# A change to a kernel

A Trainium2 kernel in Tile for eight cores. Each change is traced through the code before it is run; then its result is given, and at the end why.

## The inputs

From the reference program:

~~~python
D_MODEL = 1024
BATCH = 1
SEQ = 1024
DEPTH = 1
CHUNK = 64
HEAD_DIM = 64
RWKV_WIDTH = D_MODEL // 2
ATT_WIDTH = D_MODEL - RWKV_WIDTH
MIX_WIDTH = RWKV_WIDTH + ATT_WIDTH
RWKV_HEADS = RWKV_WIDTH // HEAD_DIM
ATT_HEADS = ATT_WIDTH // HEAD_DIM
KV_HEADS = 2
GROUP = ATT_HEADS // KV_HEADS
KV_WIDTH = KV_HEADS * HEAD_DIM
WINDOW = 128
WINDOW_CHUNKS = WINDOW // CHUNK
DECAY_LORA = 32
ICLR_LORA = 32
VALUE_LORA = 32
GATE_LORA = 96
D_FF = 2816
CONV_WIDTH = 3
N_ATT_COLS = ATT_WIDTH + 2 * KV_WIDTH
N_RWKV_COLS0 = 3 * RWKV_WIDTH + DECAY_LORA + ICLR_LORA + GATE_LORA
N_RWKV_COLS = N_RWKV_COLS0 + VALUE_LORA
N_IN0 = N_ATT_COLS + N_RWKV_COLS0
N_IN = N_ATT_COLS + N_RWKV_COLS
RMS_EPS = 1e-6
LNX_EPS = 64e-5
NEG_INF = -1e30
kernel_name = "hybrid_rwkv7_swa_sink_convffn_adaln"
~~~

The reference program's inputs, by name, type and shape, before any split over the cores:

~~~text
x: bfloat16 [1, 1024, 1024]
c: bfloat16 [1, 1024]
ada_w: bfloat16 [1, 1024, 6144]
ada_b: bfloat16 [1, 6144]
norm_mix_g: bfloat16 [1, 1024]
norm_ffn_g: bfloat16 [1, 1024]
w_in0: bfloat16 [1024, 2464]
w_in: bfloat16 [0, 1024, 2496]
shift_mu0: bfloat16 [1696]
shift_mu: bfloat16 [0, 1728]
rwkv_w0: bfloat16 [1, 512]
rwkv_w_up: bfloat16 [1, 32, 512]
rwkv_a0: bfloat16 [1, 512]
rwkv_a_up: bfloat16 [1, 32, 512]
rwkv_v0: bfloat16 [0, 512]
rwkv_v_up: bfloat16 [0, 32, 512]
rwkv_g_up: bfloat16 [1, 96, 512]
rwkv_k_k: bfloat16 [1, 512]
rwkv_k_a: bfloat16 [1, 512]
rwkv_r_k: bfloat16 [1, 8, 64]
rwkv_lnx_g: bfloat16 [1, 512]
rwkv_lnx_b: bfloat16 [1, 512]
attn_q_gain: bfloat16 [1, 64]
attn_k_gain: bfloat16 [1, 64]
attn_sinks: bfloat16 [1, 8]
w_out: bfloat16 [1, 1024, 1024]
ffn_w_up: bfloat16 [1, 1024, 5632]
ffn_conv_w: bfloat16 [1, 3, 5632]
ffn_conv_b: bfloat16 [1, 5632]
ffn_w_down: bfloat16 [1, 2816, 1024]
~~~

## The kernel

This version passes the check below. Parts that the changes do not touch are left out, as marked.

~~~python
import math
import ml_dtypes
import numpy as np
import concourse.bass as bass
import concourse.tile as tile
from concourse import mybir
from concourse.libnrt import logical_to_physical_core_id
from concourse.replica_groups import PhysicalAddress, get_dma_mask_from_physical
BF = mybir.dt.bfloat16
F32 = mybir.dt.float32
U8 = mybir.dt.uint8
ACT = mybir.ActivationFunctionType
OP = mybir.AluOpType
GROUPS = [list(range(8))]
E05 = math.exp(-0.5)
REF = 32.0 * E05
NEG = -1e30
def input_shard_spec():
    s = ("core_a", "core_b", "hbm")
    return {
        "x": (None, s, None),
        "ada_w": (None, None, s),
# ... lines 23 to 54 left out
def kernel(tc, ins, outs):
    nc = tc.nc
    V, A, G, T, SP = nc.vector, nc.scalar, nc.gpsimd, nc.tensor, nc.sync
# ... lines 58 to 66 left out
    with es:
# ... lines 68 to 70 left out
        def after(a, b, kind=mybir.DependencyClass.Sync):
            tc.add_manual_dep(a.ins, b.ins.name, mybir.DependencyInfo(kind, mybir.DependencyReason.DATA), reason="order")
        NOSYNC = mybir.DependencyClass.NoSync
        def bank(dt=F32):
            return ps.tile([128, 512 if dt == F32 else 1024], dt, name="b", tag="b")
        def abank(dt=F32):
            return ps.tile([128, 512 if dt == F32 else 1024], dt, name="a", tag="a", bufs=2)
        def cbank(dt=F32):
            return ps.tile([128, 512 if dt == F32 else 1024], dt, name="c", tag="c", bufs=1)
        def gbank(dt=F32):
            return ps.tile([128, 512 if dt == F32 else 1024], dt, name="g", tag="g", bufs=1)
        p1 = tc.sbuf_pool(name="p1", bufs=1)
        p1p = p1.__enter__()
        pe = tc.sbuf_pool(name="pe", bufs=1, side="right")
        pep = pe.__enter__()
        adaw = pep.tile([128, 8, 768], BF, name="adaw")
        wr = pep.tile([128, 8, 3, 64], BF, name="wr")
        xall = pep.tile([128, 4, 8, 256], BF, name="xall")
        xs = pep.tile([128, 1024], BF, name="xs")
        xsT = pep.tile([128, 8, 128], BF, name="xsT")
        junk = pep.tile([128, 1024], BF, name="junk")
        wl = pep.tile([128, 8, 160], BF, name="wl")
        hown = pep.tile([128, 8, 192], BF, name="hown")
        wa = pep.tile([128, 8, 768], BF, name="wa")
        hT = pep.tile([128, 8, 1088], BF, name="hT")
        xo = p1p.tile([128, 1024], BF, name="xo")
        SP.dma_start(out=xo[:], in_=x[0])
        A.preload_act_table_set("natural_log_exp_and_others")
        crow = p1p.tile([16, 128], BF, name="crow")
# ... lines 100 to 102 left out
        cons = keep.tile([128, 576], BF, name="cons")
        A.dma_start(out=cons[:], in_=cst_d[:])
        adab = p1p.tile([6, 128], BF, name="adab")
# ... lines 106 to 110 left out
        def load_wr(m):
            return SP.dma_start(out=wr[:, :, m, :], in_=wv[:, :, bass.ds(pid * 64 + (768 + 512 * m), 64)])
        load_wr(1)
        NR = 8
        prow = p1p.tile([NR, 128], BF, name="prow")
        V.memset(prow[:], 0.0)
        def dup(eng, row, ap, prow=prow):
            return eng.dma_start(out=prow[row:row + 1, :].rearrange("o (t c) -> o t c", t=2),
                          in_=ap.unsqueeze(0).unsqueeze(0).to_broadcast([1, 2, 64]))
        mu = ins["shift_mu0"]
        R_W0, R_A0, R_KK, R_MR, R_MK, R_MV, R_ML, R_MG = range(8)
        R_KA, R_RK, R_LG, R_LB, R_QG, R_KG = range(6)
        prow2 = p1p.tile([6, 128], BF, name="prow2")
# ... lines 124 to 126 left out
        G.dma_start(out=prow[R_MG:R_MG + 1, 0:96], in_=mu[1600:1696].unsqueeze(0))
        for r, src in ((R_KA, ins["rwkv_k_a"][0, :]), (R_RK, ins["rwkv_r_k"][0, 0, :]), (R_LG, ins["rwkv_lnx_g"][0, :]),
                       (R_LB, ins["rwkv_lnx_b"][0, :]), (R_QG, ins["attn_q_gain"][0, :]), (R_KG, ins["attn_k_gain"][0, :])):
            dup(SP, r, src, prow2)
        lup = p1p.tile([128, 2, 64], BF, name="lup")
# ... lines 132 to 142 left out
        ident32 = keep.tile([128, 128], F32, name="ident32")
        V.tensor_copy(out=ident32[:], in_=ident)
        refp = keep.tile([128, 5], F32, name="refp")
        for i, val in enumerate((REF, -REF, 64e-5, 1e-6, 1.0)):
            G.memset(refp[:, i:i + 1], val)
        wb = cbank()
        def warm(n, behind=None):
            for i in range(n):
                t = T.matmul(wb[:], ident, cons[:, 0:512], start=True, stop=True)
                if behind is not None and i == 0:
                    after(t, behind, NOSYNC)
            return t
        pb = abank(BF)
        T.transpose(pb[:, 0:16], crow[:], ident[0:16, 0:16])
        cT = keep.tile([128, 16], F32, name="cT")
        V.tensor_copy(out=cT[:], in_=pb[:, 0:16])
        cth = p1p.tile([128, 8], F32, name="cth")
        A.activation(out=cth[:], in_=cT[:, 0:8], func=ACT.Exp, scale=-1.0)
        V.tensor_scalar(out=cth[:], in0=cth[:], scalar1=1.0, scalar2=None, op0=OP.add)
        V.reciprocal(out=cth[:], in_=cth[:])
        csil = p1p.tile([128, 8], BF, name="csil")
        V.tensor_tensor(out=csil[:], in0=cth[:], in1=cT[:, 0:8], op=OP.mult)
        ss = p1p.tile([128, 1], F32, name="ss")
# ... lines 166 to 168 left out
        V.tensor_scalar(out=xs[:], in0=xo[:], scalar1=ss[:, 0:1], scalar2=None, op0=OP.mult)
# ... lines 170 to 172 left out
        V.tensor_copy(out=xsT[:], in_=pt[:].rearrange("p (k t) -> p k t", k=8))
        xoT = keep.tile([128, 8, 130], F32, name="xoT")
# ... lines 175 to 184 left out
        m6 = p1p.tile([128, 6], F32, name="m6")
        V.tensor_copy(out=m6[:], in_=pa[:, 0:6])
        pa2 = abank()
        w1_ = warm(7, T.transpose(pa2[0:6, 0:128], m6[:], ident32[:]))
        m6r = keep.tile([6, 128], F32, name="m6r")
# ... lines 190 to 192 left out
        prm = keep.tile([128, 32], F32, name="prm")
        V.tensor_copy(out=prm[:, 0:NR], in_=pp[:, 0:NR])
        def P(i):
            return prm[:, i:i + 1]
        V.tensor_scalar(out=prm[:, 16:21], in0=prm[:, R_MR:R_MG + 1], scalar1=-1.0, scalar2=1.0, op0=OP.mult, op1=OP.add)
        M1 = {R_MR: 16, R_MK: 17, R_MV: 18, R_ML: 19, R_MG: 20}
        V.tensor_scalar(out=prm[:, 21:23], in0=prm[:, R_W0:R_A0 + 1], scalar1=0.5, scalar2=None, op0=OP.mult)
        HW0, HA0 = P(21), P(22)
        mall = keep.tile([48, 128], F32, name="mall")
        with tc.collective(replica_groups=GROUPS, shared_outs=[mall[:], xall[:]], sems=5) as cc:
            def gather(q):
                return cc.remote_dma_broadcast_einops(xall[:, q], xsT[:, 2 * q:2 * q + 2, :].rearrange("p k t -> p (k t)"),
                                                      remote_sem=cc.sems[q], repeat="R p f -> S p R f")
# ... lines 206 to 215 left out
        mod = keep.tile([128, 48], F32, name="mod")
        modi = V.tensor_copy(out=mod[:], in_=pm[:, 0:48])
        SH1, SC1, G1, SH2, SC2, G2 = [mod[:, 8 * s:8 * s + 8] for s in range(6)]
        gs1 = keep.tile([128, 8], F32, name="gs1")
        V.scalar_tensor_tensor(out=gs1[:], in0=SC1, scalar=1.0, in1=cT[:, 8:16], op0=OP.add, op1=OP.mult)
# ... lines 221 to 231 left out
        msk = p1p.tile([128, 1024], U8, name="msk")
# ... lines 233 to 235 left out
        gup = p1p.tile([96, 64], BF, name="gup")
        late.append(SP.dma_start(out=gup[:], in_=ins["rwkv_g_up"][0]))
        amk = p1p.tile([128, 192], BF, name="amk")
        late.append(SP.dma_start(out=amk[:], in_=am_d[bass.ds(pid, 1), :, :].rearrange("o p c -> p (o c)")))
        snk = p1p.tile([128, 8], BF, name="snk")
        late.append(SP.dma_start(out=snk[:], in_=ins["attn_sinks"][0, :].partition_broadcast(128)))
        wout = wp.tile([128, 8, 1024], BF, name="wout")
        late.append(SP.dma_start(out=wout[:], in_=ins["w_out"][0].rearrange("(k p) n -> p k n", p=128)))
        flg = keep.tile([128, 1], F32, name="flg")
        late.append(SP.dma_start(out=flg[:], in_=fl_d[bass.ds(pid, 1), :, :].rearrange("o p c -> p (o c)")))
        cw = ins["ffn_conv_w"]
        frow = keep.tile([128, 2, 128], BF, name="frow")
# ... lines 248 to 252 left out
        g2row = keep.tile([8, 128], BF, name="g2row")
# ... lines 254 to 258 left out
        after(V.tensor_copy(out=lup[64:128], in_=lup[0:64]), htm[0], NOSYNC)
        rset = p1p.tile([128, 512], BF, name="rset")
        G.memset(rset[:], 1.0)
        G.memset(rset[:].rearrange("p (c t) -> p c t", c=8)[:, :, 0:1], 0.0)
        def proj(w_of_k, b, ks, behind=None):
            for k in ks:
                for h in range(2):
                    pl_ = T.matmul(b[64 * h:64 * h + 64, :], w_of_k(k), hT[:, k, 64 + 512 * h:576 + 512 * h],
                                   start=(k == 0), stop=(k == 7))
                    if behind:
                        after(pl_, behind, NOSYNC)
            return pl_
        blkr = (bank(), bank(), bank())
        wlkr = (wl[:, :, 0:64], wr[:, :, 1, :], wr[:, :, 0, :])
        for n, ks in ((0, (0, 1)), (1, (0, 1)), (0, (2, 3)), (1, (2, 3)), (0, (4, 5)), (0, (6, 7)), (1, (4, 5, 6, 7)), (2, range(5))):
            prl = proj(lambda k: wlkr[n][:, k, :], blkr[n], ks)
        vbank = cbank()
        last = [None]
        sti_ = []
        def shift(b, mi, dt=BF):
            st = p1p.tile([128, 514], BF, name=f"st{mi}", tag="st", bufs=2)
# ... lines 280 to 285 left out
            p = p1p.tile([128, 512], dt, name=f"p{mi}")
# ... lines 287 to 291 left out
        th = p1p.tile([128, 512], BF, name="th")
# ... lines 293 to 295 left out
        def lora(wi, src):
            b = abank()
            for h in (0, 64):
                lol = T.matmul(b[h:h + 64, :], lup[h:h + 64, wi, :], src[h:h + 64, :], start=True, stop=True)
                after(lol, prl, NOSYNC)
            return b, lol
# ... lines 302 to 304 left out
        kkr = p1p.tile([128, 512], BF, name="kkr")
        V.tensor_scalar(out=kkr[:], in0=pk[:], scalar1=P(R_KK), scalar2=None, op0=OP.mult)
        ksq = p1p.tile([128, 512], BF, name="ksq")
# ... lines 308 to 314 left out
        tw = p1p.tile([128, 512], F32, name="tw", tag="f0", bufs=1)
        twi = A.activation(out=tw[:], in_=pw[:], func=ACT.Tanh, scale=0.5, bias=HW0)
        V.tensor_scalar(out=tw[:], in0=tw[:], scalar1=-0.5 * E05, scalar2=-0.5 * E05, op0=OP.mult, op1=OP.add)
        ta = p1p.tile([128, 512], BF, name="ta")
        tai = A.activation(out=ta[:], in_=pal[:], func=ACT.Tanh, scale=0.5, bias=HA0)
        nega = p1p.tile([128, 512], BF, name="nega")
        after(sti_[-1], A.activation(out=nega[:], in_=ta[:], func=ACT.Copy, scale=-0.5, bias=-0.5), NOSYNC)
        ngi = G.tensor_tensor(out=nega[:], in0=nega[:], in1=kkr[:], op=OP.mult)
        cum = p1p.tile([128, 512], F32, name="cum", tag="f1", bufs=1)
        cumi = V.tensor_tensor_scan(out=cum[:], data0=rset[:], data1=tw[:], initial=0.0, op0=OP.mult, op1=OP.add)
        rn = p1p.tile([128, 8], F32, name="rn")
        rnb = p1p.tile([128, 8], BF, name="rnb")
        after(V.reciprocal(out=rn[:], in_=pn[:, 0:8]), cumi, NOSYNC)
# ... lines 328 to 331 left out
        prm2 = keep.tile([128, 16], F32, name="prm2")
        after(V.tensor_copy(out=prm2[:, 0:6], in_=pp2[:, 0:6]), rnbi, NOSYNC)
        def P2(i):
            return prm2[:, i:i + 1]
        V.tensor_scalar(out=prm2[:, 8:9], in0=P2(R_KA), scalar1=0.5, scalar2=None, op0=OP.mult)
        V.tensor_scalar(out=prm2[:, 9:10], in0=P2(R_KA), scalar1=-0.5, scalar2=1.0, op0=OP.mult, op1=OP.add)
        V.scalar_tensor_tensor(out=prm2[:, 10:11], in0=P2(R_QG), scalar=0.125, in1=P2(R_KG), op0=OP.mult, op1=OP.mult)
        HKA, FKA = P2(8), P2(9)
        rnp = bank()
# ... lines 341 to 343 left out
        Pt = p1p.tile([128, 8, 68], BF, name="Pt")
        G.memset(Pt[:, :, 3:4], math.exp(REF))
        cum8 = cum[:].rearrange("p (c t) -> p c t", c=8)
        Pc = p1p.tile([128, 8], F32, name="Pc")
        iP = p1p.tile([128, 512], BF, name="iP")
# ... lines 349 to 356 left out
        AR = p1p.tile([128, 2, 512], BF, name="AR")
        s8 = lambda t: t[:].rearrange("p (c t) -> p c t", c=8)
        bt = p1p.tile([128, 512], BF, name="bt")
        V.tensor_tensor(out=nega[:], in0=nega[:], in1=iP[:], op=OP.mult)
        V.tensor_tensor(out=AR[:, 0, :].rearrange("p (c t) -> p c t", c=8), in0=s8(kkr), in1=Pt[:, :, 3:67], op=OP.mult)
        V.tensor_tensor(out=bt[:], in0=rnp[:], in1=nega[:], op=OP.mult)
        V.tensor_tensor(out=AR[:, 1, :].rearrange("p (c t) -> p c t", c=8), in0=s8(pr), in1=Pt[:, :, 4:68], op=OP.mult)
        k2 = p1p.tile([128, 512], BF, name="k2")
        ta2 = p1p.tile([128, 512], BF, name="ta2")
        after(G.tensor_scalar(out=ta2[:], in0=ta[:], scalar1=HKA, scalar2=FKA, op0=OP.mult, op1=OP.add), ngi, NOSYNC)
        G.tensor_tensor(out=k2[:], in0=pk[:], in1=ta2[:], op=OP.mult)
        kt = p1p.tile([128, 512], BF, name="kt")
        kti = G.tensor_tensor(out=kt[:], in0=k2[:], in1=iP[:], op=OP.mult)
        rk = p1p.tile([128, 512], BF, name="rk")
        after(G.tensor_tensor(out=rk[:], in0=pr[:], in1=k2[:], op=OP.mult), kti, NOSYNC)
        G.tensor_scalar(out=rk[:], in0=rk[:], scalar1=P2(R_RK), scalar2=None, op0=OP.mult)
        V.tensor_copy(out=hown[:], in_=hT[:, :, bass.ds(pid * 128, 192)])
        bq = abank()
# ... lines 375 to 379 left out
        Q = [slice(0, 64), slice(64, 128)]
        GB = p1p.tile([128, 8, 2, 64], BF, name="GB")
        GK = p1p.tile([128, 8, 2, 64], BF, name="GK")
        M0 = p1p.tile([128, 8, 64], BF, name="M0")
# ... lines 384 to 391 left out
        mk14 = msk[:, 0:512].rearrange("p (c a t) -> p c a t", c=4, a=2)
        bm = [bank(), bank()]
        bs = [bank(), bank()]
        for h in range(2):
            for _, cl, e in hsubs(h):
                T.matmul(bm[h][Q[e], 64 * cl:64 * cl + 64], AR[Q[h], 0, tsl(cl, e)], bt[Q[h], tsl(cl, e)], start=True, stop=True)
            for _, cl, e in hsubs(h):
                matl = T.matmul(bs[h][Q[e], 128 * cl:128 * cl + 128], bt[Q[h], tsl(cl, e)], AR[Q[h], :, tsl(cl, e)],
                         start=True, stop=True)
            V.copy_predicated(out=M0[:, 4 * h:4 * h + 4, :], mask=mk2[:, 0:4, :],
                              data=bm[h][:, 0:256].rearrange("p (c t) -> p c t", c=4))
            gbi = V.copy_predicated(out=GB[:, 4 * h:4 * h + 4, 0, :], mask=mk14[:, :, 0, :],
                              data=bs[h][:].rearrange("p (c a t) -> p c a t", c=4, a=2)[:, :, 0, :])
        bkv = abank()
        for k in range(8):
            kvl_ = T.matmul(bkv[:, 0:192], wa[:, k, 512:640], hown[:, k, :], start=(k == 0), stop=(k == 7))
            after(kvl_, matl, NOSYNC)
        MR = p1p.tile([128, 8, 3, 64], BF, name="MR", tag="MR", bufs=2)
        pin = lambda a, b: (after(a, b, NOSYNC), a)[1]
        inv0 = V.tensor_tensor(out=MR[:, :, 2, :], in0=GB[:, :, 0, :], in1=i64.unsqueeze(1).to_broadcast([128, 8, 64]), op=OP.add)
        sql = []
        def square(h, m, mt, dst, both=True):
            b = bank()
            for _, cl, e in hsubs(h):
                c = 4 * h + cl
                q_ = T.matmul(b[Q[e], 128 * cl:128 * cl + 64], mt(Q[e], c), m(Q[e], c), start=True, stop=True)
                if both:
                    T.matmul(b[Q[e], 128 * cl + 64:128 * cl + 128], m(Q[e], c), mt(Q[e], c), start=True, stop=True)
            ev = A.copy if h == 0 else V.tensor_copy
            n_ = 2 if both else 1
            sql.append(q_)
            return ev(out=dst[:, 4 * h:4 * h + 4, 0:n_, :], in_=b[:].rearrange("p (c a t) -> p c a t", c=4, a=2)[:, :, 0:n_, :])
        mev = [square(h, lambda q, c: M0[q, c, :], lambda q, c: GB[q, c, 0, :], MR) for h in range(2)]
        pin(inv0, mev[1])
        after(V.scalar_tensor_tensor(out=pv[:], in0=pvb[:], scalar=P(M1[R_MV]), in1=pvs[:, 0:512], op0=OP.mult, op1=OP.add), gbi, NOSYNC)
        def incl(vb):
            for h in range(2):
                pin(V.copy_predicated(out=GB[:, 4 * h:4 * h + 4, 1, :], mask=mk14[:, :, 1, :],
                                  data=bs[h][:].rearrange("p (c a t) -> p c a t", c=4, a=2)[:, :, 1, :]), vb)
        TM = p1p.tile([128, 8, 3, 64], BF, name="TM")
        X = p1p.tile([128, 8, 128], BF, name="X")
        def time_major(h, pb_, ab):
            b = cbank(BF)
            for cl in range(4):
                t1 = slice(128 * cl, 128 * cl + 128)
                for n, src in enumerate((AR[Q[h], 0, t1], bt[Q[h], t1], kt[Q[h], t1], pv[Q[h], t1])):
                    o = 256 * cl + 64 * n
                    pin(T.transpose(b[:, o:o + 64], src, ident[Q[h], Q[h]]), pb_)
            src = b[:].rearrange("p (c n t) -> p c n t", c=4, n=4)
            pin(A.copy(out=X[:, 4 * h:4 * h + 4, 0:64], in_=src[:, :, 0, :]), ab)
            pin(A.copy(out=TM[:, 4 * h:4 * h + 4, :, :], in_=src[:, :, 1:4, :]), ab)
        qT = p1p.tile([128, 4, 128], BF, name="qT")
        A.copy(out=qT[:, 0:2], in_=bq[:, 0:256].rearrange("p (a t) -> p a t", a=2))
        asq = p1p.tile([128, 704], BF, name="asq")
        A.activation(out=asq[:, 0:256], in_=bq[:, 0:256], func=ACT.Square)
        A.activation(out=asq[:, 512:704], in_=bkv[:, 0:192], func=ACT.Square)
        bgo = gbank()
        for k in range(8):
            bgl_ = T.matmul(bgo[0:96, 0:129], wl[:, k, 64:160], hown[:, k, 63:192], start=(k == 0), stop=(k == 7))
            after(bgl_, sql[1], NOSYNC)
        gst = p1p.tile([96, 128], BF, name="gst")
        A.activation(out=gst[:], in_=bgo[0:96, 0:128], func=ACT.Copy, scale=prm[0:96, R_MG:R_MG + 1])
        gl = p1p.tile([96, 128], F32, name="gl")
        V.scalar_tensor_tensor(out=gl[:], in0=bgo[0:96, 1:129], scalar=prm[0:96, 20:21], in1=gst[:], op0=OP.mult, op1=OP.add)
        after(A.activation(out=gl[:], in_=gl[:], func=ACT.Exp, scale=-1.0), log_set, NOSYNC)
        A.activation(out=gl[:], in_=gl[:], func=ACT.Ln, bias=refp[0:96, 4:5])
        gso = p1p.tile([96, 128], BF, name="gso")
        A.activation(out=gso[:], in_=gl[:], func=ACT.Exp, scale=-1.0)
        gall = p1p.tile([96, 8, 128], BF, name="gall")
        with tc.collective(replica_groups=GROUPS, shared_outs=[gall[:]], sems=1) as cc:
            n_ = cc.remote_dma_broadcast_einops(gall[:], gso[:], remote_sem=cc.sems[0], repeat="R p f -> S p R f")
            cc.wait_inc(cc.sems[0], n_, acquire=[gall[:]])
        va = p1p.tile([96, 128], BF, name="va")
        vb = p1p.tile([96, 128], BF, name="vb")
        an = p1p.tile([128, 200], F32, name="an")
        def queries(pb_, ab):
            for a in range(2, 4):
                for k in range(8):
                    pin(T.matmul(bq[:, 128 * a:128 * a + 128], wa[:, k, 128 * a:128 * a + 128],
                                 hown[:, k, 64:192], start=(k == 0), stop=(k == 7)), pb_)
            pin(A.copy(out=qT[:, 2:4], in_=bq[:, 256:512].rearrange("p (a t) -> p a t", a=2)), ab)
            pin(A.activation(out=asq[:, 256:512], in_=bq[:, 256:512], func=ACT.Square), ab)
        def values(pb_, ab):
            b = cbank()
            for j, t_ in enumerate((va, vb)):
                for k in range(8):
                    pin(T.matmul(b[0:96, 128 * j:128 * j + 128], hown[:, k, 96 * j:96 * j + 96], wa[:, k, 640:768],
                                 start=(k == 0), stop=(k == 7)), pb_)
            pin(A.copy(out=va[:], in_=b[0:96, 0:128]), ab)
            pin(A.copy(out=vb[:], in_=b[0:96, 128:256]), ab)
        def norms(aa, pb_, ab):
            for a in aa:
                pin(T.matmul(bkv[:, 192 + 2 * a:194 + 2 * a], asq[:, 128 * a:128 * a + 128], oblk[:, ::64], start=True, stop=True), pb_)
            o = (0, 4) if aa[0] == 0 else (4, 8)
            if aa[0] == 0:
                pin(T.matmul(bkv[:, 200:392], oblk, asq[:, 512:704], start=True, stop=True), pb_)
                pin(A.activation(out=an[:, 8:200], in_=bkv[:, 200:392], func=ACT.Ln, scale=1.0 / 64, bias=refp[:, 3:4]), ab)
                A.activation(out=an[:, 8:200], in_=an[:, 8:200], func=ACT.Exp, scale=-0.5)
            pin(A.activation(out=an[:, o[0]:o[1]], in_=bkv[:, 192 + o[0]:192 + o[1]], func=ACT.Ln, scale=1.0 / 64, bias=refp[:, 3:4]), ab)
            A.activation(out=an[:, o[0]:o[1]], in_=an[:, o[0]:o[1]], func=ACT.Exp, scale=-0.5)
        def akv(pb_, ab):
            b = cbank()
            for h, cl, e in subs:
                c = 4 * h + cl
                pin(T.matmul(b[Q[e], 64 * c:64 * c + 64], GK[Q[e], c, 0, :], TM[Q[e], c, 2, :], start=True, stop=True), pb_)
            pin(A.copy(out=X[:, :, 64:128], in_=b[:].rearrange("p (c t) -> p c t", c=8)), ab)
        def mat1(dst, src, h, pb_, vb):
            b = cbank()
            for _, cl, e in hsubs(h):
                pin(T.matmul(b[Q[e], 128 * cl:128 * cl + 128], src[Q[h], tsl(cl, e)], AR[Q[h], :, tsl(cl, e)],
                             start=True, stop=True), pb_)
            pin(V.copy_predicated(out=dst[:, 4 * h:4 * h + 4, :, :].rearrange("p c a t -> p c (a t)"), mask=mk1,
                                  data=b[:].rearrange("p (c t) -> p c t", c=4)), vb)
        nsnk = p1p.tile([128, 8], F32, name="nsnk")
        pin(V.tensor_scalar(out=nsnk[:], in0=snk[:], scalar1=-1.0, scalar2=None, op0=OP.mult), inv0)
        mx = p1p.tile([128, 8], F32, name="mx")
        nmx = p1p.tile([128, 8], F32, name="nmx")
        den = p1p.tile([128, 8], F32, name="den")
        es_ = p1p.tile([128, 8], F32, name="es_")
        prb = p1p.tile([128, 8, 192], BF, name="prb")
        def score_mm(a, b_, pb_, get=None):
            s = slice(64 * b_, 64 * b_ + 64)
            b = (get or abank)()
            pin(T.matmul(b[:, 0:384].rearrange("p (i t) -> p i t", i=2), ident, amk[:].unsqueeze(1).to_broadcast([128, 2, 192]),
                         start=True, stop=False), pb_)
            for i in range(2):
                sl_ = T.matmul(b[:, 192 * i:192 * i + 192], qT[s, 2 * a + i, :], kT[s, a, :], start=False, stop=(i == 1))
            return b, sl_
        def scores(a, b_, b, vb):
            hs = slice(4 * a + b_, 4 * a + 4, 2)
            pin(V.tensor_reduce(out=mx[:, hs], in_=b[:, 0:384].rearrange("p (i t) -> p i t", i=2), axis=mybir.AxisListType.X, op=OP.max), vb)
            V.scalar_tensor_tensor(out=nmx[:, hs], in0=mx[:, hs], scalar=-1.0, in1=an[:, hs], op0=OP.mult, op1=OP.mult)
            V.tensor_tensor(out=nmx[:, hs], in0=nmx[:, hs], in1=nsnk[:, hs], op=OP.min)
            for i in range(2):
                g = 4 * a + 2 * i + b_
                A.activation(out=prb[:, g, :], in_=b[:, 192 * i:192 * i + 192], func=ACT.Exp, bias=nmx[:, g:g + 1],
                             scale=an[:, g:g + 1], accum_out=den[:, g:g + 1])
        def normalise(a, vb):
            h4 = slice(4 * a, 4 * a + 4)
            pin(V.tensor_tensor(out=es_[:, h4], in0=nmx[:, h4], in1=nsnk[:, h4], op=OP.subtract), vb)
            A.activation(out=es_[:, h4], in_=es_[:, h4], func=ACT.Exp)
            pin(V.tensor_tensor(out=den[:, h4], in0=den[:, h4], in1=es_[:, h4], op=OP.add), vb)
            V.reciprocal(out=den[:, h4], in_=den[:, h4])
            for g in range(4 * a, 4 * a + 4):
                n_ = V.tensor_scalar(out=prb[:, g, :], in0=prb[:, g, :], scalar1=den[:, g:g + 1], scalar2=None, op0=OP.mult)
            return n_
        kT = p1p.tile([128, 2, 192], BF, name="kT")
        def keys(b_, vb):
                pin(V.scalar_tensor_tensor(out=kT[Q[b_], b_, :], in0=bkv[Q[b_], 0:192], scalar=prm2[Q[b_], 10:11], in1=an[Q[b_], 8:200],
                                           op0=OP.mult, op1=OP.mult), vb)
                pin(V.tensor_copy(out=kT[Q[1 - b_], b_, :], in_=kT[Q[b_], b_, :]), vb)
        sb = []
        for n in range(1, 6):
            Mn = p1p.tile([128, 8, 3, 64], BF, name="MR", tag="MR", bufs=2)
            if n < 5:
                nev = [square(h, lambda q, c: MR[q, c, 0, :], lambda q, c: MR[q, c, 1, :], Mn, n < 4) for h in range(2)]
            bt_ = [gbank(), bank()]
            tev = []
            for h in range(2):
                for _, cl, e in hsubs(h):
                    c = 4 * h + cl
                    o = slice(64 * cl, 64 * cl + 64)
                    tl = T.matmul(bt_[h][Q[e], o], MR[Q[e], c, 0, :], MR[Q[e], c, 2, :], start=True, stop=(h == 1))
                    if h == 0:
                        tl = T.matmul(bt_[h][Q[e], o], i64[Q[e], :], MR[Q[e], c, 2, :], start=False, stop=True)
                src = bt_[h][:, 0:256].rearrange("p (c t) -> p c t", c=4)
                if h == 0:
                    tev.append(A.copy(out=Mn[:, 0:4, 2, :], in_=src))
                else:
                    tev.append(V.tensor_tensor(out=Mn[:, 4:8, 2, :], in0=src, in1=MR[:, 4:8, 2, :], op=OP.add))
            if n == 1:
                incl(mev[1])
                time_major(0, tl, nev[0])
            if n == 2:
                time_major(1, tl, nev[0])
                mat1(GK, kt, 0, tl, nev[1])
            if n == 3:
                mat1(GK, kt, 1, tl, nev[1])
                norms((0, 1), tl, nev[0])
                queries(tl, nev[0])
            if n == 4:
                akv(tl, nev[0])
                keys(0, nev[1])
                norms((2, 3), tl, tev[0])
            if n == 5:
                keys(1, tev[1])
                sb.append(score_mm(0, 0, tl)[0])
            MR, mev = Mn, nev
        Xc = p1p.tile([128, 8, 128], BF, name="Xc")
        for h in range(2):
            b = bank()
            for _, cl, e in hsubs(h):
                c = 4 * h + cl
                xcm = T.matmul(b[Q[e], 128 * cl:128 * cl + 128], MR[Q[e], c, 2, :], X[Q[e], c, :], start=True, stop=True)
            ev = A.copy if h == 0 else V.tensor_copy
            xci = ev(out=Xc[:, 4 * h:4 * h + 4, :], in_=b[:].rearrange("p (c t) -> p c t", c=4))
            if h == 0:
                xc0 = xci
        sb.append(score_mm(0, 1, xcm)[0])
        GT = p1p.tile([128, 8, 64], BF, name="GT")
        HZ = p1p.tile([128, 8, 2, 64], F32, name="HZ")
        V.memset(HZ[:, :, 0, :], 0.0)
        bs = [bank(), bank()]
        bh = [bank(), bank()]
        v4 = lambda b, lo: b[:, lo:lo + 256].rearrange("p (c t) -> p c t", c=4)
        for e in range(2):
            for h in range(2):
                T.matmul(bs[e][Q[h], 0:256].rearrange("p (c t) -> p c t", c=4), i64[Q[e], :],
                         i64[Q[e], :].unsqueeze(1).to_broadcast([64, 4, 64]), start=True, stop=False)
                for cl in range(4):
                    T.matmul(bs[e][Q[h], 64 * cl:64 * cl + 64], Xc[Q[e], 4 * h + cl, 0:64], TM[Q[e], 4 * h + cl, 0, :],
                             start=False, stop=(cl == 3))
            A.copy(out=GT[:, e::2, :], in_=v4(bs[e], 0))
        for e in range(2):
            for h in range(2):
                for cl in range(4):
                    c, o = 4 * h + cl, slice(64 * cl, 64 * cl + 64)
                    T.matmul(bh[e][Q[h], o], TM[Q[e], c, 0, :], Xc[Q[e], c, 64:128], start=True, stop=False)
                    hzl = T.matmul(bh[e][Q[h], o], TM[Q[e], c, 1, :], TM[Q[e], c, 2, :], start=False, stop=True)
            V.tensor_tensor(out=HZ[:, e::2, 1, :], in0=v4(bh[e], 0),
                            in1=Pc[:, e::2].unsqueeze(2).to_broadcast([128, 4, 64]), op=OP.mult)
        Z = p1p.tile([128, 8, 2, 64], BF, name="Z")
        for i in (0, 4):
            V.tensor_copy(out=Z[:, i, 0, :], in_=i64)
            V.memset(Z[:, i, 1, :], 0.0)
        ZE = p1p.tile([128, 2, 2, 64], BF, name="ZE")
        ET = p1p.tile([128, 64], BF, name="ET")
        SS = p1p.tile([128, 2, 64], BF, name="SS")
        QT = p1p.tile([128, 8, 64], BF, name="QT")
        y1 = p1p.tile([128, 512], F32, name="y1", tag="f0", bufs=1)
        W = p1p.tile([128, 512], BF, name="W")
        def step(i):
            b = bank()
            p = slice(0, 64) if i == 7 else slice(0, 128)
            for h in range(1 if i == 7 else 2):
                m_ = T.matmul(b[Q[h], 0:128], GT[Q[h], i, :], Z[Q[h], i, :, :], start=True, stop=True)
            v_ = V.scalar_tensor_tensor(out=ZE[p, i // 4, :, :] if i % 4 == 3 else Z[p, i + 1, :, :],
                                   in0=b[p, 0:128].rearrange("p (a t) -> p a t", a=2),
                                   scalar=Pc[p, i:i + 1], in1=HZ[p, i, :, :], op0=OP.mult, op1=OP.add)
            return m_, v_
        def qt(e):
            b = (cbank, bank)[e]()
            for h in range(2):
                for cl in range(4):
                    T.matmul(b[Q[h], 64 * cl:64 * cl + 64], Xc[Q[e], 4 * h + cl, 0:64], GB[Q[e], 4 * h + cl, 1, :],
                             start=True, stop=True)
            V.tensor_tensor(out=QT[:, e::2, :], in0=v4(b, 0),
                            in1=AR[:, 1, :].rearrange("p (c t) -> p c t", c=8)[:, e::2, :], op=OP.add)
            for h in range(2):
                for cl in range(4):
                    c, o = 4 * h + cl, slice(256 + 64 * cl, 320 + 64 * cl)
                    T.matmul(b[Q[h], o], Xc[Q[e], c, 64:128], GB[Q[e], c, 1, :], start=True, stop=False)
                    T.matmul(b[Q[h], o], TM[Q[e], c, 2, :], GK[Q[e], c, 1, :], start=False, stop=True)
            return A.copy(out=y1[:].rearrange("p (c t) -> p c t", c=8)[:, e::2, :], in_=v4(b, 256))
        for j in range(4):
            step(j)
            m_, v_ = step(4 + j)
            if j == 0:
                values(m_, v_)
            if j == 1:
                bb = cbank()
                pin(T.matmul(bb[:], oblk, rk[:], start=True, stop=True), m_)
                bon = p1p.tile([128, 512], BF, name="bon")
                pin(A.copy(out=bon[:], in_=bb[:]), v_)
                G.tensor_tensor(out=bon[:], in0=bon[:], in1=pv[:], op=OP.mult)
                G.tensor_scalar(out=bon[:], in0=bon[:], scalar1=P2(R_LB), scalar2=None, op0=OP.add)
            if j == 1:
                sb.append(score_mm(1, 0, m_, gbank)[0])
            if j == 2:
                qt(0)
            if j == 3:
                qt(1)
                sb.append(score_mm(1, 1, m_)[0])
            if j < 3:
                scores(j // 2, j % 2, sb[j], v_)
        normalise(0, v_)
        bw = cbank()
        for h, i in [(h, i) for i in range(8) for h in range(2) if 8 * h + i > 3]:
            bwl = T.matmul(bw[Q[h], 64 * i:64 * i + 64], Z[Q[h], i, 0, :], QT[Q[h], i, :], start=True, stop=True)
        b = bank(BF)
        T.transpose(b[Q[1], 0:64], ZE[Q[1], 0, 0, :], ident[Q[1], Q[1]])
        T.transpose(b[Q[0], 0:64], ZE[Q[0], 1, 0, :], ident[Q[0], Q[0]])
        V.tensor_copy(out=ET[:], in_=b[:, 0:64])
        b = bank()
        T.matmul(b[Q[0], 0:64], ET[Q[0], :], ZE[Q[0], 0, 1, :], start=True, stop=True)
        V.tensor_tensor(out=SS[Q[1], 0, :], in0=b[Q[0], 0:64], in1=ZE[Q[0], 1, 1, :], op=OP.add)
        A.copy(out=W[:, 256:512], in_=bw[:, 256:512])
        wl_ = A.copy(out=W[Q[1], 0:256], in_=bw[Q[1], 0:256])
        T.matmul(b[Q[1], 0:64], ET[Q[1], :], SS[Q[1], 0, :], start=True, stop=True)
        ssl = V.tensor_tensor(out=SS[Q[1], 1, :], in0=b[Q[1], 0:64], in1=ZE[Q[1], 0, 1, :], op=OP.add)
        scores(1, 1, sb[3], v_)
        prl_ = normalise(1, ssl)
        by = bank()
        yb = p1p.tile([128, 512], BF, name="yb")
        ysq = p1p.tile([128, 512], BF, name="ysq")
        rv = p1p.tile([128, 512], F32, name="rv", tag="f1", bufs=1)
        rvb = p1p.tile([128, 512], BF, name="rvb")
        HC = (slice(0, 256), slice(256, 512))
        for c in range(2):
            for h in range(2):
                for i in range(4 * c, 4 * c + 4):
                    o = slice(64 * i, 64 * i + 64)
                    T.matmul(by[Q[h], o], Z[Q[h], i, 1, :], QT[Q[h], i, :], start=True, stop=(h == 0 and c == 0))
                    if h == 0 and c:
                        byl = T.matmul(by[Q[0], o], ZE[Q[0], 0, 1, :], W[Q[0], o], start=False, stop=True)
                    elif h:
                        byl = T.matmul(by[Q[1], o], SS[Q[1], c, :], W[Q[1], o], start=False, stop=True)
        bg = cbank()
        for h in range(2):
            bgl = pin(T.matmul(bg[Q[h], :], gup[:], gall[:, 4 * h:4 * h + 4, :].rearrange("p r t -> p (r t)"), start=True, stop=True), byl)
        sg = p1p.tile([128, 512], BF, name="sg")
        pin(A.copy(out=sg[:], in_=bg[:]), wl_)
        G.tensor_tensor(out=bon[:], in0=bon[:], in1=sg[:], op=OP.mult)
        bcs, bvs = [bank(), bank()], [gbank(), bank()]
        for c in range(2):
            ybl = V.tensor_tensor(out=yb[:, HC[c]], in0=by[:, HC[c]], in1=y1[:, HC[c]], op=OP.add)
        bcls = []
        for c in range(2):
            bcl = T.matmul(bcs[c][:, 0:256], cmat, yb[:, HC[c]], start=True, stop=True)
            bcls.append(bcl)
            A.activation(out=ysq[:, HC[c]], in_=bcs[c][:, 0:256], func=ACT.Square, scale=0.125)
        for c in range(2):
            gnl = T.matmul(bvs[c][:, 0:256], oblk, ysq[:, HC[c]], start=True, stop=True)
            A.activation(out=rv[:, HC[c]], in_=bvs[c][:, 0:256], func=ACT.Ln, bias=refp[:, 2:3])
            A.activation(out=rvb[:, HC[c]], in_=rv[:, HC[c]], func=ACT.Exp, scale=-0.5)
        pab = p1p.tile([96, 2, 2, 4, 128], BF, name="pab")
        for q in range(2):
            b1 = abank(BF)
            for i in range(4):
                for kk_ in range(2):
                    t_ = T.transpose(b1[0:96, 512 * kk_ + 128 * i:512 * kk_ + 128 * i + 128], prb[:, 4 * q + i, 96 * kk_:96 * kk_ + 96], ident)
                    pin(t_, (bgl, bcls[0], bcls[1], gnl)[2 * q + (i > 1)])
            pin(V.tensor_copy(out=pab[:, q], in_=b1[0:96, :].rearrange("p (k i t) -> p k i t", k=2, i=4)), prl_)
        bo = abank()
        for i in range(8):
            kv, g = i // 4, i
            s = slice(64 * (i % 2), 64 * (i % 2) + 64)
            o = slice(128 * (i // 2), 128 * (i // 2) + 128)
            T.matmul(bo[s, o], va[:, 64 * kv:64 * kv + 64], pab[:, g // 4, 0, g % 4, :], start=True, stop=False)
            pvl = T.matmul(bo[s, o], vb[:, 64 * kv:64 * kv + 64], pab[:, g // 4, 1, g % 4, :], start=False, stop=True)
        wb = gbank()
        warm(3, pvl)
        oH = keep.tile([128, 12, 2], BF, name="oH")
        V.tensor_copy(out=oH[:, 0:4, :], in_=bo[:].rearrange("p (a t) -> p a t", a=4)[:, :, 126:128])
        oT = keep.tile([128, 4, 130], BF, name="oT")
        A.copy(out=oT[:, :, 2:130], in_=bo[:].rearrange("p (a t) -> p a t", a=4))
        z = p1p.tile([128, 512], BF, name="z")
        ysend = keep.tile([64, 8, 130], BF, name="ysend")
        V.memset(ysend[:, 0, 0:2], 0.0)
        for c in range(2):
            V.scalar_tensor_tensor(out=z[:, HC[c]], in0=bcs[c][:, 0:256], scalar=P2(R_LG), in1=sg[:, HC[c]], op0=OP.mult, op1=OP.mult)
        for c in range(2):
            V.tensor_tensor(out=z[:, HC[c]], in0=z[:, HC[c]], in1=rvb[:, HC[c]], op=OP.mult)
            for h in range(2):
                ysl = V.tensor_tensor(out=ysend[:, 4 * h + 2 * c:4 * h + 2 * c + 2, 2:130],
                                in0=z[Q[h], HC[c]].rearrange("p (c t) -> p c t", c=2),
                                in1=bon[Q[h], HC[c]].rearrange("p (c t) -> p c t", c=2), op=OP.add)
        V.tensor_copy(out=ysend[:, 1:8, 0:2], in_=ysend[:, 0:7, 128:130])
        pe.__exit__(None, None, None)
        w1 = es.enter_context(tc.sbuf_pool(name="w1", bufs=1, side="right", reuse_waits="tile"))
        NFT = 22
        NU1, ND1 = 8, 4
        wuv = ins["ffn_w_up"][0].rearrange("(k p) (g n) -> p k g n", p=128, g=2)
        wdv = ins["ffn_w_down"][0].rearrange("(f p) n -> p f n", p=128)
        wup, wdn = [], []
        def load_up(pool, behind=None):
            q = len(wup)
            t = pool.tile([128, 8, 2, 256], BF, name=f"wup{q}")
            for g in range(2):
                d = SP.dma_start(out=t[:, :, g, :], in_=wuv[:, :, g, 256 * q:256 * q + 256])
                if behind:
                    after(d, behind)
            wup.append(t)
        def load_dn(pool, behind=None):
            q = len(wdn)
            t = pool.tile([128, 2, 1024], BF, name=f"wdn{q}")
            d = SP.dma_start(out=t[:], in_=wdv[:, 2 * q:2 * q + 2, :])
            if behind:
                after(d, behind)
            wdn.append(t)
        for q in range(NU1 - 1):
            load_up(w1)
        G.tensor_copy(out=oH[:, 4:12, :], in_=xoT[:, :, 128:130])
        oall = keep.tile([128, 8, 24], BF, name="oall")
        with tc.collective(replica_groups=GROUPS, shared_outs=[oall[:]], sems=1) as cc:
            (s1,) = cc.sems
            n = cc.remote_dma_broadcast_einops(oall[:], oH[:].rearrange("p a t -> p (a t)"), remote_sem=s1,
                                               repeat="R p f -> S p R f")
            cc.wait_inc(s1, n, acquire=[oall[:]])
        prev_ = oall[:, bass.ds((pid + 7) % 8, 1), :].rearrange("p o (a t) -> p (o a) t", a=12)
        G.tensor_copy(out=oT[:, :, 0:2], in_=prev_[:, 0:4, :])
        G.tensor_copy(out=xoT[:, :, 0:2], in_=prev_[:, 4:12, :])
        pt = bank(BF)
        for i in range(2):
            T.transpose(pt[:, 128 * i:128 * i + 128], frow[:, i, :], ident)
        T.transpose(pt[:, 256:264], g2row[:], ident[0:8, 0:8])
        fpm = keep.tile([128, 264], F32, name="fpm")
        pin(V.tensor_copy(out=fpm[:], in_=pt[:, 0:264]), ysl)
        CB = lambda f: fpm[:, f:f + 1]
        CW = lambda j, f: fpm[:, (64, 128, 192)[j] + f:(64, 128, 192)[j] + f + 1]
        gs2 = keep.tile([128, 8], F32, name="gs2")
        V.scalar_tensor_tensor(out=gs2[:], in0=SC2, scalar=1.0, in1=fpm[:, 256:264], op0=OP.add, op1=OP.mult)
        yall = keep.tile([64, 8, 130], BF, name="yall")
        with tc.collective(replica_groups=GROUPS, shared_outs=[yall[:]], sems=1) as cc:
            (s2,) = cc.sems
            n = cc.remote_dma_broadcast_einops(yall[:], ysend[:], remote_sem=s2, rearrange="R p S f -> S p R f")
            cc.wait_inc(s2, n, acquire=[yall[:]])
        ob = [bank() for _ in range(4)]
        mixo = [ob[m // 2][:, 130 * (m % 2):130 * (m % 2) + 130] for m in range(8)]
        for m in range(8):
            for k in range(4):
                o_last = T.matmul(mixo[m], wout[:, 4 + k, 128 * m:128 * m + 128], oT[:, k, :], start=(m % 2 == 0 and k == 0), stop=False)
                if m % 2 == 0 and k == 0:
                    o_first = o_last
                after(o_last, gnl if o_first is o_last else o_first, NOSYNC)
        yT = keep.tile([128, 4, 130], BF, name="yT")
        yv = yall[:].rearrange("p (a b) f -> p b a f", b=2)
        yti = V.tensor_copy(out=yT[0:64], in_=yv[:, 0])
        V.tensor_copy(out=yT[64:128], in_=yv[:, 1])
        p1.__exit__(None, None, None)
        w2 = es.enter_context(tc.sbuf_pool(name="w2", bufs=1, reuse_waits="tile"))
        for what in "dddduddudduddud":
            if what == "u":
                load_up(w1 if len(wup) < NU1 else w2, yti)
            else:
                load_dn(w1 if len(wdn) < ND1 else w2, yti)
        p2 = es.enter_context(tc.sbuf_pool(name="p2", bufs=1, reuse_waits="tile"))
        xm = p2.tile([128, 8, 130], F32, name="xm")
        bms = abank()
        xqs = []
        for m in range(8):
            if m % 2 == 0:
                for j in range(m, m + 2):
                    for k in range(4):
# ... lines 826 to 829 left out
            xq = p2.tile([128, 130], BF, name=f"xq{m}")
            xql = A.activation(out=xq[:], in_=xm[:, m, :], func=ACT.Square)
            xqs.append(xq)
        for m in range(8):
            bml = pin(T.matmul(bms[:, 0:130], ones, xqs[m][:], start=(m == 0), stop=(m == 7)), yml)
        wb = cbank()
        warm(6, bml)
        rs = p2.tile([128, 130], F32, name="rs")
# ... lines 838 to 840 left out
        h2 = p2.tile([128, 8, 130], BF, name="h2")
        sh2f = keep.tile([128, 8], F32, name="sh2f")
        after(V.tensor_scalar(out=sh2f[:], in0=SH2, scalar1=flg[:, 0:1], scalar2=None, op0=OP.mult), yti, NOSYNC)
        xn2 = p2.tile([128, 8, 130], F32, name="xn2")
# ... lines 845 to 852 left out
        gT = p2.tile([128, NFT, 128], BF, name="gT")
        ring = [0]
        def ubank():
            ring[0] += 1
            return (bank, abank, bank, bank, abank, bank, gbank)[ring[0] % 7]()
        def up_mm(b, f, g, k):
            T.matmul(b[:, 0:130], wup[f // 2][:, k, g, 128 * (f % 2):128 * (f % 2) + 128], h2[:, k, :], start=(k == 0), stop=(k == 7))
        def up_act(bs, f):
            acc = []
            for g in range(2):
                b = bs[g]
                fi = 22 * g + f
                t = p2.tile([128, 128], F32, name=f"t{g}", tag=f"t{g}", bufs=3)
# ... lines 866 to 869 left out
            sl = p2.tile([128, 128], F32, name="sl", tag="sl", bufs=3)
            A.activation(out=sl[:], in_=acc[0][:], func=ACT.Silu)
            (V if f >= NFT - 2 else G).tensor_tensor(out=gT[:, f, :], in0=sl[:], in1=acc[1][:], op=OP.mult)
        def down_mm(o, m, f, t=slice(0, 128), first=True, last=True):
            return T.matmul(o, wdn[f // 2][:, f % 2, 128 * m:128 * m + 128], gT[:, f, t], start=(f == 0 and first), stop=(f == NFT - 1 and last))
        FIRST, LAG = 2, 5
        bd = cbank()
        bs = [[ubank(), ubank()] for _ in range(FIRST)]
        for k in range(8):
# ... lines 879 to 899 left out
        xf = p2.tile([128, 8, 128], BF, name="xf")
        pieces = []
        PIECES = ((0, 2, 0, 128), (2, 4, 0, 128), (4, 6, 0, 128), (6, 8, 0, 64), (6, 8, 64, 128))
        for lo_, hi, r0, r1 in PIECES:
# ... lines 904 to 906 left out
            for m in range(lo_, hi):
                if m < 4:
                    o = bd[:, 128 * m:128 * m + 128]
                else:
                    o = (abank, gbank)[m % 2]()[:, 0:r1 - r0]
                    for f in range(NFT):
                        d = down_mm(o, m, f, rows)
# ... lines 914 to 918 left out
            piece = p2.tile([r1 - r0, n_], BF, name=f"piece{lo_}_{r0}")
            A.copy(out=piece[:], in_=pt[0:r1 - r0, 0:n_])
            pieces.append(piece)
        whole = {lo_: p2.tile([128, 8, 128 * (hi - lo_)], BF, name=f"got{lo_}") for lo_, hi, r0, r1 in PIECES if r0 == 0}
        got = [whole[lo_][r0:r1] for lo_, hi, r0, r1 in PIECES]
        with tc.collective(replica_groups=GROUPS, shared_outs=[g[:] for g in whole.values()], sems=len(PIECES)) as cc:
            for arm in tc.SwitchCoreId([mybir.EngineType.Pool, mybir.EngineType.SP], n=128):
                rank = arm.logical % 8
# ... lines 927 to 936 left out
~~~

## The check

Each version is built for the chip and then run in the instruction-level simulator with its race detector on. The run must end, and the outputs must be finite and agree with the reference within bounds. A version can fail by a data race, a semaphore race, a deadlock, NaN or inf, wrong values, a read of memory that it has not written, or a refusal by the build. The simulator fills memory that was never written with NaN and refuses most reads of bytes that still belong to an earlier tile. Tile gives a tile its slot at its first write; tiles of one tag take their slots in the order in which the code first writes them, while other ready work may be reordered; a deadlock over slots is found when the kernel is built. The race detector takes semaphore waits and drains, with what follows from them, as order. Queue order serves between TensorE's matmuls and transposes, except in the row-tile case below; on another engine it does not order a compute instruction's write after an earlier compute instruction's read, whatever the distance. It also counts as data races, when nothing orders them, two engines on one PSUM bank and 32-partition quadrant, reads included; two matmuls from different row tiles of one tiling mode into one bank and quadrant; and two Pool instructions in which different Q7 cores both read or both write the same 16 partitions, the cores being counted from each operand's start partition. A wait on an engine's compute instruction covers its earlier compute instructions. Most reads of SBUF or PSUM bytes last written under another tensor's name are refused, padding included.

## Change 1, to the kernel above

~~~diff
--- before.py
+++ after.py
@@ -472,7 +472,7 @@
             pin(A.copy(out=qT[:, 2:4], in_=bq[:, 256:512].rearrange("p (a t) -> p a t", a=2)), ab)
             pin(A.activation(out=asq[:, 256:512], in_=bq[:, 256:512], func=ACT.Square), ab)
         def values(pb_, ab):
-            b = cbank()
+            b = gbank()
             for j, t_ in enumerate((va, vb)):
                 for k in range(8):
                     pin(T.matmul(b[0:96, 128 * j:128 * j + 128], hown[:, k, 96 * j:96 * j + 96], wa[:, k, 640:768],
@@ -588,6 +588,7 @@
             if h == 0:
                 xc0 = xci
         sb.append(score_mm(0, 1, xcm)[0])
+        scores(0, 0, sb[0], xci)
         GT = p1p.tile([128, 8, 64], BF, name="GT")
         HZ = p1p.tile([128, 8, 2, 64], F32, name="HZ")
         V.memset(HZ[:, :, 0, :], 0.0)
@@ -647,8 +648,6 @@
             step(j)
             m_, v_ = step(4 + j)
             if j == 0:
-                values(m_, v_)
-            if j == 1:
                 bb = cbank()
                 pin(T.matmul(bb[:], oblk, rk[:], start=True, stop=True), m_)
                 bon = p1p.tile([128, 512], BF, name="bon")
@@ -662,8 +661,8 @@
             if j == 3:
                 qt(1)
                 sb.append(score_mm(1, 1, m_)[0])
-            if j < 3:
-                scores(j // 2, j % 2, sb[j], v_)
+            if j in (0, 2):
+                scores((j + 1) // 2, (j + 1) % 2, sb[j // 2 + 1], v_)
         normalise(0, v_)
         bw = cbank()
         for h, i in [(h, i) for i in range(8) for h in range(2) if 8 * h + i > 3]:
@@ -679,7 +678,8 @@
         wl_ = A.copy(out=W[Q[1], 0:256], in_=bw[Q[1], 0:256])
         T.matmul(b[Q[1], 0:64], ET[Q[1], :], SS[Q[1], 0, :], start=True, stop=True)
         ssl = V.tensor_tensor(out=SS[Q[1], 1, :], in0=b[Q[1], 0:64], in1=ZE[Q[1], 0, 1, :], op=OP.add)
-        scores(1, 1, sb[3], v_)
+        scores(1, 1, sb[3], ssl)
+        values(bwl, wl_)
         prl_ = normalise(1, ssl)
         by = bank()
         yb = p1p.tile([128, 512], BF, name="yb")
@@ -714,6 +714,9 @@
             gnl = T.matmul(bvs[c][:, 0:256], oblk, ysq[:, HC[c]], start=True, stop=True)
             A.activation(out=rv[:, HC[c]], in_=bvs[c][:, 0:256], func=ACT.Ln, bias=refp[:, 2:3])
             A.activation(out=rvb[:, HC[c]], in_=rv[:, HC[c]], func=ACT.Exp, scale=-0.5)
+        z = p1p.tile([128, 512], BF, name="z")
+        for c in range(2):
+            zl_ = V.scalar_tensor_tensor(out=z[:, HC[c]], in0=bcs[c][:, 0:256], scalar=P2(R_LG), in1=sg[:, HC[c]], op0=OP.mult, op1=OP.mult)
         pab = p1p.tile([96, 2, 2, 4, 128], BF, name="pab")
         for q in range(2):
             b1 = abank(BF)
@@ -721,7 +724,7 @@
                 for kk_ in range(2):
                     t_ = T.transpose(b1[0:96, 512 * kk_ + 128 * i:512 * kk_ + 128 * i + 128], prb[:, 4 * q + i, 96 * kk_:96 * kk_ + 96], ident)
                     pin(t_, (bgl, bcls[0], bcls[1], gnl)[2 * q + (i > 1)])
-            pin(V.tensor_copy(out=pab[:, q], in_=b1[0:96, :].rearrange("p (k i t) -> p k i t", k=2, i=4)), prl_)
+            pin(V.tensor_copy(out=pab[:, q], in_=b1[0:96, :].rearrange("p (k i t) -> p k i t", k=2, i=4)), (prl_, zl_)[q])
         bo = abank()
         for i in range(8):
             kv, g = i // 4, i
@@ -735,11 +738,8 @@
         V.tensor_copy(out=oH[:, 0:4, :], in_=bo[:].rearrange("p (a t) -> p a t", a=4)[:, :, 126:128])
         oT = keep.tile([128, 4, 130], BF, name="oT")
         A.copy(out=oT[:, :, 2:130], in_=bo[:].rearrange("p (a t) -> p a t", a=4))
-        z = p1p.tile([128, 512], BF, name="z")
         ysend = keep.tile([64, 8, 130], BF, name="ysend")
         V.memset(ysend[:, 0, 0:2], 0.0)
-        for c in range(2):
-            V.scalar_tensor_tensor(out=z[:, HC[c]], in0=bcs[c][:, 0:256], scalar=P2(R_LG), in1=sg[:, HC[c]], op0=OP.mult, op1=OP.mult)
         for c in range(2):
             V.tensor_tensor(out=z[:, HC[c]], in0=z[:, HC[c]], in1=rvb[:, HC[c]], op=OP.mult)
             for h in range(2):
~~~

### Trace

1. The hunks, in order.
 - `values`: its PSUM tile moves from tag "c" (one slot) to tag "g" (one slot).
 - After `score_mm(0, 1, xcm)`: an early `scores(0, 0, sb[0], xci)` reads the first "a" score bank and writes `mx`, `nmx`, `den`, `prb`.
 - j loop: `values` leaves j == 0, and the `bb`/`bon` block (tag "c") moves from j == 1 to j == 0.
 - j loop: `if j < 3: scores(j // 2, j % 2, sb[j], v_)` becomes `if j in (0, 2): scores((j + 1) // 2, (j + 1) % 2, sb[j // 2 + 1], v_)`.
 - After the loop: `scores(1, 1, sb[3], ssl)` has a new pin, and `values(bwl, wl_)` follows it.
 - `z` and its two `scalar_tensor_tensor` move up before `pab`. The second `pab` copy is pinned on `zl_`.

2. Does tag "g" deadlock? The first writes in code order are `bt_[0]` of n = 5, `score_mm(1, 0, m_, gbank)` at j = 1, `values`, `bvs[0]`, then the late `wb`.
 - `values` needs `sb[2]` released. Its readers are one `tensor_reduce` and two `A.activation` traced at j = 2, pinned behind `v_` of j = 2, and these need nothing from `values`.
 - The matmuls of `values` wait on `bwl`, and its copies on `wl_`. Both come from `bw`, `Z` and `QT`, which do not read `va` or `vb`.
 - `bvs[0]` is first written by a matmul on `ysq`, after the two copies of `values`. No edge points backwards, so there is no cycle here.

3. Tag "c" now runs `akv`, `bb` (j = 0), `qt(0)` (j = 2), `bw`, `bg`.
 - `bb` is drained by `pin(A.copy(out=bon[:], in_=bb[:]), v_)`, whose `v_` is the step at j = 0.
 - `qt(0)` is drained by the `QT` add and the `y1` copy.
 - `bw` is drained by the `W` copies.
 Each release comes from instructions traced before the next first write.

4. Tag "a" has two slots. `sb[0]` and `sb[1]` take them after `bq` and `bkv` are drained.
 - `sb[3]` at j = 3 needs one of the two released. The early `scores(0, 0, sb[0], xci)` releases the first.
 - `scores(0, 1, sb[1], v_)` at j = 0 releases the second for `b1` of q = 0.
 - `b1` of q = 1 follows the release of `sb[3]`, whose readers are pinned on `ssl`; `ssl` does not depend on `b1`. No cycle.

5. Does the early `scores(0, 0, ...)` read written bytes? `an[:, 0:4:2]` is written by `norms((0, 1), tl, nev[0])` at n = 3, `nsnk` is written before the n loop, and `sb[0]` at n = 5. The `prb`, `den`, `mx` and `nmx` tiles are allocated above. All operands are written under their own names.

6. The j loop, run by hand. The list fills as `sb[0]` = (a 0, b_ 0), `sb[1]` = (0, 1), `sb[2]` = (1, 0) at j = 1, and `sb[3]` = (1, 1) at j = 3.
 - j = 0: `(0 + 1) // 2 = 0`, `1 % 2 = 1`, and index `0 // 2 + 1 = 1`. The call is `scores(0, 1, sb[1], v_)`, and bank and arguments agree.
 - j = 1: no call.
 - j = 2: `3 // 2 = 1`, `3 % 2 = 1`, and index `2 // 2 + 1 = 2`. The call is `scores(1, 1, sb[2], v_)`. But `sb[2]` was made by `score_mm(1, 0, ...)`, so `b_` disagrees with its bank.
 - j = 3: no call.
 - After the loop: `scores(1, 1, sb[3], ssl)`.

7. Which columns does that leave? In `scores`, `hs = slice(4 * a + b_, 4 * a + 4, 2)` and `g = 4 * a + 2 * i + b_`.
 - (0, 0) writes columns 0 and 2.
 - (0, 1) writes 1 and 3.
 - (1, 1) on `sb[2]` writes 5 and 7 from the scores of heads 4 and 6.
 - (1, 1) on `sb[3]` writes 5 and 7 again, this time with the right scores.
 Columns 4 and 6 are written by no call. Is there another writer? `mx`, `nmx`, `den` and `prb` are allocated just above `score_mm`. The only other writes to `den` and `prb` are the in-place ones of `normalise`, and `nmx` has none outside `scores`. The names are created after the early left-out regions, and the later left-out lines come after the use.

8. Who reads columns 4 and 6? `normalise(1, ssl)` has `h4 = slice(4, 8)`, and its first instruction is `V.tensor_tensor(out=es_[:, h4], in0=nmx[:, h4], in1=nsnk[:, h4], op=OP.subtract)`. It takes `nmx[:, 4]` and `nmx[:, 6]`, which nothing has written. The next add reads `den[:, 4]` and `den[:, 6]`, and the loop `for g in range(4 * a, 4 * a + 4)` reads `prb[:, 4, :]` and `prb[:, 6, :]`. All are unwritten. These tiles have their own tags in `p1p` with one buffer, so no earlier tile of the tag left data there; the simulator's fill is NaN.

9. Does any ordering remove it? The reads are traced after every writer, and the missing writer exists in no schedule. If the read were allowed, NaN would go through `reciprocal` and the `prb` scaling into `pab`, `bo` and `oT`, so the output could not be finite either.

10. The remaining hunk: `z` reads `bcs[c]` and `sg`. `sg` is written by `A.copy(out=sg[:], in_=bg[:])` traced before, and `bcs` by the `cmat` matmuls. VectorE takes one PSUM input here and the other is in SBUF, which fits the Trainium skill's PSUM page, where a Vector instruction may have at most one tensor input from PSUM. ScalarE reads the same `bcs` banks for `ysq`, and Tile serialises two engines on one bank within a tensor.

11. `zl_` as a pin: after the loop it names the c = 1 instruction, which needs `sg` and `bcs[1]`. Neither waits on `pab[:, 1]`. The tag "b" banks alive around there are `by`, `bcs[0]`, `bcs[1]` and `bvs[1]`. Draining `bcs` earlier can only free slots sooner.

12. Weighing. No slot cycle, race or illegal operand was found. The index slip at j = 2 is certain on every schedule: heads 4 and 6 get no softmax statistics or probabilities, and `normalise(1, ssl)` reads them. The forecast is a failure first met as a read of memory never written, at `nmx[:, 4:8]`. The nearest alternative is the same fault being reported as NaN.

Verdict before the run: it reads memory that it has not written, or goes out of bounds (chance of passing: 3 in 100).

### Result

The version read memory that it had not written, or went out of bounds.

~~~text
concourse.bass_interp.WorkerFailure: Worker process crashed during simulation: 1 (exit code 1), 2 (exit code 1), 3 (exit code 1), 4 (exit code 1), 5 (exit code 1), 6 (exit code 1), 7 (exit code 1), 8 (exit code 1)
Worker 1 raised RuntimeError: Attempt to read data for sbuf tensor nmx_642 (id: 89) accessed memory that's partially uninitialized
(The other workers' errors are in this exception's `raised`, and on stderr.)
~~~

## Trying a fix

Steps 6 to 8 found this fault. Worker 1's partially uninitialized `nmx_642` (id 89) is `nmx`, whose columns 4 and 6 lack a writer because the changed call at j = 2 passes `b_` = 1 with `sb[2]`. That call must pass (1, 0).

~~~diff
--- before.py
+++ after.py
@@ -663,5 +663,5 @@
                 sb.append(score_mm(1, 1, m_)[0])
             if j in (0, 2):
-                scores((j + 1) // 2, (j + 1) % 2, sb[j // 2 + 1], v_)
+                scores(j // 2, 1 - j // 2, sb[j // 2 + 1], v_)
         normalise(0, v_)
         bw = cbank()
~~~

The loop now calls (0, 1) with `sb[1]` and (1, 0) with `sb[2]`; with the two calls outside it, all eight columns are written once. No tile, bank or pin is added. The remaining risk is a fault that the crash hid, in the moved `values`, `bb` or `z`. The slots of tags a, c, g and b are each released by earlier-traced readers, so a pass is likely. Chance of passing: 90 in 100.

The patched version passed the check.

The pass confirms that the arguments at j = 2 were the fault, and that the moved `values`, `bb` and `z` bring nothing the check reports; the patched version was not run on a chip. The patch cures the fault, adds no order and gives up no part of the change. The other printed `scores` calls match their banks, so no other place needs mending. The moves passed together, and no run tested one alone.

## Why change 1 failed

The deciding rule, that unwritten bytes may as a rule not be read, comes from the check. The old kernel was protected by `scores(j // 2, j % 2, sb[j], v_)`, which gave (1, 0) for `sb[2]`.

A chip would be harmed (not run): heads 4 and 6 would multiply values by whatever bytes `prb` held, scaled by a reciprocal that is also made from unwritten bytes of `den` and `nmx`.

The trace in hindsight. Step 6 decided it by running j = 0 and j = 2 by hand against the order in which `sb` is filled. Step 7 turned the slip into columns, and step 8 found the first reader. Steps 6 to 8 hold.

The patched version differs from the failing one only in the `scores` arguments, so its pass settles, for the simulator, the doubts closed in steps 2 to 4, 10 and 11: the moved `values`, `bb` and `z` bring no slot deadlock and no reported race. Step 9's NaN path was not run, since the read was refused first.

To carry over. When calls in a loop are shifted and their indices rewritten as arithmetic on the loop variable, list each trip's arguments beside the call that made the buffer passed in, and tick off every column a later reader takes.
